# A change to a kernel

A Trainium2 kernel in raw Bass. Each change is traced through the code before it is run; then its result is given, and at the end why.

## The inputs

From the reference program:

~~~python
D_MODEL = 1024
BATCH = 1
SEQ = 512
DEPTH = 2
MIX_WIDTH = D_MODEL // 2
RET_HEADS = 4
RET_V_DIM = MIX_WIDTH // RET_HEADS
RET_QK_DIM = RET_V_DIM // 2
RET_CHUNK = 128
SC_WIDTH = MIX_WIDTH
SC_KERNEL = 3
CF_WIDTH = MIX_WIDTH
CF_KERNEL = 31
N_BRANCH = 3
D_FF = int(round(8 * D_MODEL / 3 / 256)) * 256
FFN_KERNEL = 3
ROPE_BASE = 10000.0
EPS = 1e-6
IN_SIZES = [RET_HEADS * RET_QK_DIM, RET_HEADS * RET_QK_DIM, MIX_WIDTH, MIX_WIDTH,
            SC_WIDTH, SC_WIDTH, SC_WIDTH, CF_WIDTH, CF_WIDTH, N_BRANCH * D_MODEL]
IN_WIDTH = sum(IN_SIZES)
CHUNK = 64
GM_WIDTH = 1024
GM_GROUPS = 4
GM_BLOCK = 128
MLA_HEADS = 8
MLA_NOPE = 128
MLA_ROPE = 64
MLA_VDIM = 128
MLA_QK_DIM = MLA_NOPE + MLA_ROPE
MLA_Q_RANK = 384
MLA_KV_RANK = 256
MLA_WIDTH = MLA_HEADS * MLA_VDIM
ROPE_THETA = 10000.0
Q_BLOCK = 128
LRU_WIDTH = 1280
LRU_BLOCKS = 16
LRU_BW = LRU_WIDTH // LRU_BLOCKS
LRU_C = 8.0
CONV_W = 4
N_IN = sum(IN_SIZES_2)
_drawn_inputs = setup_inputs
def setup_inputs(seed=0):
    out = dict(first_inputs(seed))
    for name, value in second_inputs(seed + 1).items():
        if name != "x":
            out[name + "_2"] = value
    return out
def setup_inputs(seed=0):
    import zlib
    import numpy as np
    out = dict(_drawn_inputs(seed))
    spreads = {}
    factors = {'cf_ln_b': 6.903,
     'pre_norm_g_2': 3.065,
     'gm_ln_g_2': 8.0,
     'gm_ln_b_2': 8.0,
     'gm_bs_2': 7.64,
     'mla_q_norm_g_2': 8.0,
     'mla_kv_norm_g_2': 8.0,
     'lru_conv_b_2': 22.772,
     'lru_b_a_2': 64.0,
     'lru_b_x_2': 64.0,
     'post_norm_g_2': 4.797}
    for name, (base, spread) in spreads.items():
        noise = np.random.default_rng([zlib.crc32(name.encode()), seed]).standard_normal(out[name].shape)
        drawn = base * np.exp(spread * noise) if base else spread * noise
        out[name] = __import__('jax').numpy.asarray(drawn.astype(out[name].dtype))
    for name, factor in factors.items():
        out[name] = (out[name] * factor).astype(out[name].dtype)
    return out
~~~

## The kernel

This version passes the check below. Parts that the changes do not touch are left out, as marked.

~~~python
from contextlib import ExitStack
import concourse.bass as bass
import numpy as np
from concourse import mybir
F32 = mybir.dt.float32
F32R = mybir.dt.float32r
ALU = mybir.AluOpType
ACT = mybir.ActivationFunctionType
AX_X = mybir.AxisListType.X
P = 128
S = 512
NT = S // P
# ... lines 13 to 19 left out
NF = 22
# ... lines 21 to 67 left out
        A, L = "w_in_2", l + 2
# ... lines 69 to 124 left out
    at, out = 0, {}
# ... lines 126 to 133 left out
NV = max(NV1, NV2)
CHUNKS = plan()
NAME = {name: c for c, (name, _) in enumerate(CHUNKS)}
WIDTH = [width(c) for c in CHUNKS]
NRAW, NSP, LA = 4, 4, 2
# ... lines 139 to 150 left out
EARLY = {0: ("0/ca0", "0/cb0", "0/ca1", "0/cb1"), 1: ("0/upg0", "0/upv0", "0/upg1", "0/upv1"),
# ... lines 152 to 162 left out
    def up(self, *events):
        self.n += self.step
        for e in events:
            Signal.value[e] = (self.sem, self.n)
        return self.sem, self.step
def at(*event):
    return Signal.value.get(event, (None, 0))
# ... lines 170 to 173 left out
    def wait_ge(self, sem, value):
        pass
# ... lines 176 to 178 left out
    def wait_ge(self, sem, value):
        assert sem is not None and value > 0, "a wait for what nothing signals"
        if self.past.get(id(sem), 0) < value:
            self.past[id(sem)] = value
            self.e.wait_ge(sem, value)
class Banks:
    def __init__(self):
        self.turn, self.held, self.tile, self.of = 0, set(), [None] * 8, {}
    def take(self, key, hold=False):
        while self.turn in self.held:
            self.turn = (self.turn + 1) % 8
        b = self.turn
        self.turn = (b + 1) % 8
        if hold:
            self.held.add(b)
        before, self.tile[b], self.of[key] = self.tile[b], key, b
        return b, before
    def let_go(self, key):
        self.held.discard(self.of[key])
    def take_from(self, key, old, hold=False):
# ... lines 199 to 201 left out
        before, self.tile[b], self.of[key] = self.tile[b], key, b
# ... lines 203 to 229 left out
    for L in (0, 1):
# ... lines 231 to 235 left out
    for L in (2, 3):
# ... lines 237 to 242 left out
FFN = (2, 4)
ROWS_T = {B: (24, (28, 29), (30, 31), 60) for B in (0, 1, 3)}
ROWS_T.update({B: (63, (60, 61), (67, 68), 62) for B in FFN})
ROWS_T.update({B: (32, (36, 37), (38, 39), 64) for B in (5, 6)})
ROWS_AT = {"y": 0, "new0": 1, "new1": 3, "x0": 5, "x1": 7, "turn0": 7, "turn1": 8, "lo0": 9, "lo1": 10}
# ... lines 248 to 258 left out
def build(nc, x_in, wst, vec, cst, tab, gmb, gains_in, out):
    ctx = ExitStack()
    with ctx:
# ... lines 262 to 268 left out
        X = sb("X", [P, 8 * S], F32)
# ... lines 270 to 272 left out
        vt = sb("vt", [P, 2, NV], F32)
# ... lines 274 to 276 left out
        ps = ctx.enter_context(nc.psum_tensor("ps", [P, 8, S], F32))
        ident, ones = ct[:, 0, :], ct[:, 1, :]
# ... lines 279 to 285 left out
        def F(i, n=1):
            return view("f", F32, i * S, n * S)
# ... lines 288 to 291 left out
        def xt(t, n):
            return X[:, (2 * t + n) * S:(2 * t + n + 1) * S]
# ... lines 294 to 296 left out
        def gain(B, norm, n):
            return F(ROWS_T[B][0], 4)[:, (2 * norm + n) * S:(2 * norm + n + 1) * S]
# ... lines 299 to 306 left out
        def stat(t):
            return small(4 + t)
# ... lines 309 to 320 left out
        def vec1(L, name, n=0):
            return vt[:, L % 2, V1[name] + n:]
        def vec2(L, name, n=0):
            return vt[:, L % 2, V2[name] + n:]
        s_raw = [sem(f"s_raw{i}") for i in range(NRAW)]
        s_out = sem("s_out")
        group_done = Signal(sem("s_group_done"))
        hi_cut, lo_cut = (Signal(sem(n)) for n in ("s_hi_cut", "s_lo_cut"))
        act_tile, act_hi, act_square = (Signal(sem(n)) for n in ("s_act_tile", "s_act_hi", "s_act_square"))
        dve_tile, dve_lo, dve_tap, dve_col = (Signal(sem(n)) for n in ("s_dve_tile", "s_dve_lo", "s_dve_tap",
# ... lines 331 to 337 left out
        def landed(name):
            if name not in loads:
                loads[name] = sem(f"s_{name}")
            Signal.value[("landed", name)] = (loads[name], 16)
            return loads[name], 16
# ... lines 343 to 345 left out
        def bank(key):
            return ps[:, banks.of[key], :]
        def tensor(e, w):
            def take(key, hold=False):
                b, before = banks.take(key, hold)
                if before is not None:
                    w.wait_ge(*at("free", before))
                return ps[:, b, :]
# ... lines 354 to 357 left out
            def mm(o, a, b, start, stop):
                return e.matmul(o, a, b, start=start, stop=stop, skip_group_check=True)
# ... lines 360 to 513 left out
            def gate_proj(L, b, g, p, ys, ready, first=0, kind="one"):
# ... lines 515 to 517 left out
                for j in range(8):
# ... lines 519 to 534 left out
                    else:
                        n = 8 if len(ys) == 8 else 5
                        o = None
                        for k0 in range(0, len(ys), n):
# ... lines 539 to 546 left out
                            last.then_inc(*group_done.up(("closed", NAME[name]), *ends))
            def mixer1(L):
# ... lines 549 to 556 left out
                for c in range(4):
                    slot(f"{L}/v{c}")
                    h, l = weights(f"{L}/v{c}")
                    for t in range(NT):
# ... lines 561 to 565 left out
                        if c == 3:
                            closes = (("closed", NAME[f"{L}/v3"]),) if t == NT - 1 else ()
                            last.then_inc(*group_done.up(("done", ("v", L, t)), *closes))
                        elif t == NT - 1:
                            last.then_inc(*group_done.up(("closed", NAME[f"{L}/v{c}"])))
                for h in range(4):
# ... lines 572 to 574 left out
                    for i in range(NT):
                        o = take(("qk", L, h, i))
                        mm(o[:, 0:S - P * i], F(50 + h // 2)[pr, i * P:(i + 1) * P], F(48 + h // 2)[pr, i * P:S], True,
                           True).then_inc(*group_done.up(("done", ("qk", L, h, i))))
# ... lines 579 to 586 left out
                    last.then_inc(*group_done.up(("done", ("o", L, h))))
# ... lines 588 to 603 left out
            def mixer2(L):
# ... lines 605 to 610 left out
                for p in range(2):
                    slot(f"{L}/qr{p}")
                    h, l = weights(f"{L}/qr{p}")
                    for j in range(2):
# ... lines 615 to 619 left out
                        last.then_inc(*group_done.up(("done", ("qr", L, 2 * p + j)), *closes))
                for n in range(2):
                    h, l = weights(f"{L}/vb{n}")
                    for t in range(NT):
# ... lines 624 to 630 left out
                        last.then_inc(*group_done.up(("done", ("vb", L, n, t)), *closes))
                def heads(h):
                    hi, lo = weights(f"{L}/qk{h}")
                    o = take(("qn", L, h))
                    group(o, hi, lo, [k * P for k in range(3)], qs).then_inc(*group_done.up(("done", ("qn", L, h))))
# ... lines 636 to 642 left out
                def scores(h):
# ... lines 644 to 648 left out
                    for i in range(NT):
# ... lines 650 to 654 left out
                        mm(o[:, 0:n], qr[:, b], kr_l[:, 0:n], False, True).then_inc(
                            *group_done.up(("done", ("s", L, h, i))))
                def turn(h):
                    for a, ms in enumerate(((0,), (1,), (2, 3))):
# ... lines 659 to 665 left out
                        last.then_inc(*group_done.up(("done", ("pt", L, h, a))))
                def values(h):
# ... lines 668 to 674 left out
                    last.then_inc(*group_done.up(("done", ("ob", L, h))))
                def last_gate(some):
# ... lines 677 to 681 left out
                    if some[-1] == 7:
                        last.then_inc(*group_done.up(("done", name), ("closed", NAME[name])))
# ... lines 684 to 696 left out
                for n in range(2):
                    o = [take(("va", L, n, t)) for t in range(NT)]
                    for c in range(4):
                        name = f"{L}/va{n}_{c}"
                        h, l = weights(name)
                        for t in range(NT):
# ... lines 703 to 708 left out
                            if c == 3:
                                last.then_inc(*group_done.up(("done", ("va", L, n, t)), *closes))
                            elif closes:
                                last.then_inc(*group_done.up(*closes))
# ... lines 713 to 715 left out
                for j in range(8):
# ... lines 717 to 721 left out
                    for b in range(NT):
                        w.wait_ge(*at("ln", L, b))
                        last = mm(o[:, b * P:(b + 1) * P], F(32 + 2 * b, 2)[:, j * P:(j + 1) * P],
                                  F(44)[:, (j // 2) * P:(j // 2 + 1) * P], True, True)
                    last.then_inc(*group_done.up(("done", ("mix", L, j))))
                gate_proj(L, "a", "a", "a", pair(16, 24, 8), ("a_lo", L))
                for hf in range(2):
                    for j in range(5 * hf, 5 * hf + 5):
                        tile(f"{L}/xc{j}", xs)
                    for j in range(5 * hf, 5 * hf + 5):
# ... lines 732 to 736 left out
                        o = take(("ra", L, j))
                        group(o, h, l, [k * P for k in range(len(ks))], xc).then_inc(
                            *group_done.up(("done", ("ra", L, j))))
                        o = take(("ri", L, j))
                        group(o, h, l, [(len(ks) + k) * P for k in range(len(ks))], xc).then_inc(
                            *group_done.up(("done", ("ri", L, j)), ("closed", NAME[f"{L}/lru{j}"])))
# ... lines 743 to 748 stand in the diff
            for L in (0, 1):
                mixer1(L)
                ffn(L)
            for L in (2, 3):
                mixer2(L)
        def scalar(e, w):
            cut_at = [0]
            def cut(upto):
                while cut_at[0] <= min(upto, len(CHUNKS) - 1):
                    c = cut_at[0]
                    cut_at[0] += 1
                    w.wait_ge(s_raw[c % NRAW], 16 * (c // NRAW + 1))
                    if c in KEPT:
                        w.wait_ge(*at(*KEPT_FROM[c]))
                    elif RING[c] >= NSP:
                        w.wait_ge(*at("closed", RING_AT[RING[c] - NSP]))
                    h, _ = split_at(c)
                    e.copy(h[:, 0:WIDTH[c]], raw[:, c % NRAW, 0:WIDTH[c]]).then_inc(*hi_cut.up(("hi", c)))
            def slot(name):
                cut(NAME[name] + LA)
                for step in BESIDE.get(NAME[name], ()):
                    small_step(*step)
            def small_step(what, L=None, i=None, j=None):
                if what == "tap" and i == 30:
                    w.wait_ge(*at("glu", L, j))
                    w.wait_ge(*at("landed", f"vec{L}"))
                    e.activation(F(20 + j), F(16 + j), ACT.Identity, bias=vec1(L, "cfb", j)[:, 0:1],
                                 scale=vec1(L, "cfw", 31 * j + 30)[:, 0:1]).then_inc(*act_tile.up(("tap", L, 30, j)))
                elif what == "ret_norm":
                    rs = small(2 + i % 2)
                    w.wait_ge(*at("r_shift", L, i))
                    for n in range(NT):
                        ts = slice(n * P, (n + 1) * P)
                        e.activation(F(40 + i)[:, ts], bank(("o", L, i))[:, ts], ACT.Identity, bias=rs[:, 4 + n:5 + n],
                                     scale=rs[:, n:n + 1]).then_inc(*act_tile.up(("r_norm", L, i, n), ("free", ("o", L, i))))
# ... lines 784 to 799 left out
                elif what == "n_squares":
                    tiles, acc, tmp = ((47, 48, 49), 61, (62, 63)) if i == "q" else ((50, 51), 67, (68,))
                    for n, f in enumerate(tiles):
                        w.wait_ge(*at("copied", L, f))
# ... lines 804 to 813 left out
            def squares(B, t, kind):
                for n in range(2):
                    key = ("y", B, t, n)
                    if kind == "y":
                        w.wait_ge(*at("done", key))
                    else:
                        w.wait_ge(*(at("x_new", B, t, n) if B else at("landed", f"x{t}")))
                    m = n + (0 if kind == "y" else 4)
                    if last_squares:
                        w.wait_ge(*at(*last_squares[0]))
                    last_squares[:] = [("squares", kind, B, t, n)]
                    e.activation(F(ROWS_T[B][3]), bank(key) if kind == "y" else xt(t, n), ACT.Square, scale=1.0 / 32,
                                 accum_out=stat(t)[:, m:m + 1]).then_inc(*act_square.up(("squares", kind, B, t, n)))
# ... lines 827 to 834 left out
            def copied(key, dst, event, *more):
                w.wait_ge(*at("done", key))
                for x in more:
                    w.wait_ge(*x)
                e.copy(dst, bank(key)).then_inc(*act_tile.up(event, ("free", key)))
            def boundary(B):
                L = LAYER[B]
                e0 = NAME[EARLY[B][0]] if B < 6 else len(CHUNKS)
                if B in FFN:
                    for k in range(NF):
                        slot(f"{L}/dn0_{k}")
                    for k in range(NF):
                        cut(min(NAME[f"{L}/dn1_{k}"] + LA, e0 - 1))
                        if k == ROWS_AT["y"]:
                            squares(B, 0, "y")
                            squares(B, 1, "y")
                        for t in range(2):
                            if k == ROWS_AT[f"new{t}"] + 1:
                                squares(B, t, "x")
                            if k == ROWS_AT[f"lo{t}"]:
# ... lines 855 to 862 stand in the diff
                    h_hi(B, 3)
                    cut(e0 + 5)
                    return
                for c, n in WO:
                    cut(min(NAME[f"{L}/wo{c}{n}"] + LA, e0))
                squares(B, 0, "y")
                squares(B, 1, "y")
                if B < 6:
                    squares(B, 0, "x")
                    squares(B, 1, "x")
                squares(B, 2, "y")
                if B == 6:
                    squares(B, 3, "y")
                    return
                h_hi(B, 0)
                cut(e0 + 1)
                squares(B, 2, "x")
                h_hi(B, 1)
                cut(e0 + 3)
                squares(B, 3, "y")
# ... lines 883 to 954 left out
            def ffn(L):
                for j in range(22):
                    for m, nm in enumerate(("upg", "upv")):
                        key = f"{L}/{nm}{j}"
                        slot(key)
                        w.wait_ge(*at("done", key))
                        if j > 2:
                            w.wait_ge(*at("f_lo", L, j - 3))
# ... lines 963 to 972 stand in the diff
                    hi_part(q, R(16 + j), at("f_out", L, j), ("f_hi", L, j))
                boundary(2 * L + 2)
            def mixer2(L):
                u = small(0)[:, 0:10]
                w.wait_ge(*at("landed", f"vec{L}"))
# ... lines 978 to 980 left out
                for j in range(3):
                    copied(f"{L}/cq{j}", F(47 + j), ("copied", L, 47 + j))
                for j in range(2):
                    slot(f"{L}/ckv{j}")
                    copied(f"{L}/ckv{j}", F(50 + j), ("copied", L, 50 + j))
                slot(f"{L}/kr")
                copied(f"{L}/kr", F(57), ("to_rotate", L, 4))
# ... lines 988 to 1131 left out
                        e.activation(r, r, ACT.Sqrt, scale=-1.0, bias=1.0).then_inc(*act_tile.up(("mult", L, j)))
# ... lines 1133 to 1143 left out
                            root(t)
                        last = ts
                    for x in last:
                        c_part(x)
                def cut_merged(j):
# ... lines 1149 to 1154 stand in the diff
            h_hi(0, 0)
            h_hi(0, 1)
            squares(0, 2, "x")
            cut(1)
            squares(0, 3, "x")
            cut(2)
            h_hi(0, 2)
            h_hi(0, 3)
            cut(3)
# ... lines 1164 to 1168 left out
        def vector(e, w):
            cut_at = [0]
            def cut(upto):
                while cut_at[0] <= min(upto, len(CHUNKS) - 1):
                    c = cut_at[0]
                    cut_at[0] += 1
                    w.wait_ge(*at("hi", c))
                    h, l = split_at(c)
                    e.tensor_tensor(l[:, 0:WIDTH[c]], raw[:, c % NRAW, 0:WIDTH[c]], h[:, 0:WIDTH[c]].bitcast(F32),
                                    ALU.subtract).then_inc(*lo_cut.up(("lo", c)))
# ... lines 1179 to 1185 left out
            def col(key, n, D, q, event):
                w.wait_ge(*at("done", key))
                e.tensor_scalar(q[:, 0:n], bank(key)[:, 0:n], 1.0 / D, EPS, ALU.mult, ALU.add).then_inc(
                    *dve_col.up(event, ("free", key)))
            def small_step(what, L=None, i=None, j=None):
                if what == "tap" and i < 30:
# ... lines 1192 to 1194 left out
                    e.scalar_tensor_tensor(out=C, in0=F(16 + j)[:, 0:S - s], scalar=vec1(L, "cfw", 31 * j + i)[:, 0:1],
                                           in1=C, op0=ALU.mult, op1=ALU.add).then_inc(*dve_tap.up(("tap", L, i, j)))
                elif what == "ret_norm":
# ... lines 1198 to 1208 left out
                    e.tensor_scalar(mv[:, 8:12], both[:, 1, :], EPS, None, ALU.add).then_inc(
# ... lines 1210 to 1218 left out
                elif what == "ln_centre":
                    key = ("lnm", L)
                    w.wait_ge(*at("done", key))
                    for j in range(4):
                        e.scalar_tensor_tensor(out=F(20 + j), in0=bank(key), scalar=-1.0 / 512, in1=F(20 + j),
                                               op0=ALU.mult, op1=ALU.add).then_inc(
# ... lines 1225 to 1227 left out
                elif what == "ln_out":
# ... lines 1229 to 1231 left out
                    e.scalar_tensor_tensor(out=C, in0=C, scalar=vec1(L, "lng", i)[:, 0:1], in1=bank(key), op0=ALU.mult,
                                           op1=ALU.mult).then_inc(*dve_tile.up(("ln_scaled", L, i), ("free", key)))
                    w.wait_ge(*at("ln_gate", L, i))
                    e.scalar_tensor_tensor(out=q, in0=C, scalar=vec1(L, "lnb", i)[:, 0:1], in1=q, op0=ALU.add,
                                           op1=ALU.mult).then_inc(*dve_tile.up(("ln_silu", L, i)))
# ... lines 1237 to 1239 left out
                elif what == "n_apply":
                    key = ("nrow", L, i)
                    n, src, hi, lo, tmp, gain = (3, 47, 32, 35, (64, 65, 66), "qg") if i == "q" else \
# ... lines 1243 to 1250 left out
                elif what == "layer_norm":
# ... lines 1252 to 1259 left out
                    e.tensor_scalar(mv[:, 2:3], mv[:, 1:2], EPS, None, ALU.add).then_inc(
                        *dve_col.up(("col", "va", L, i)))
                    w.wait_ge(*at("landed", f"ln{L - 2}0"))
                    e.scalar_tensor_tensor(out=vv, in0=vv, scalar=mv[:, 0:1], in1=F(40, 2), op0=ALU.subtract,
                                           op1=ALU.mult).then_inc(*dve_tile.up(("va_gain", L, i)))
                    w.wait_ge(*at("root", "va", L, i))
                    w.wait_ge(*at("va_gain", L, i))
                    w.wait_ge(*at("landed", f"ln{L - 2}1"))
                    e.scalar_tensor_tensor(out=vv, in0=vv, scalar=mv[:, 3:4], in1=F(42, 2), op0=ALU.mult,
                                           op1=ALU.add).then_inc(*dve_tile.up(("ln", L, i)))
            def mean(B, t, kind):
                m = 0 if kind == "y" else 4
# ... lines 1272 to 1291 stand in the diff
                    e.scalar_tensor_tensor(out=F(H[n]), in0=xt(t, n), scalar=stat(t)[:, 7:8], in1=gain(B, 1, n), op0=ALU.mult,
                                           op1=ALU.mult).then_inc(*dve_tile.up(("h_out", B, t, n)))
            def h_lo(B, t):
                for a in range(2):
                    key = ("tr", B, t, a)
                    w.wait_ge(*at("h_hi", B, t, a))
                    e.tensor_tensor(parts(1, t, a), turned(key), parts(0, t, a).bitcast(F32), ALU.subtract).then_inc(
                        *dve_lo.up(("h_lo", B, t, a), ("free", key)))
            def boundary(B):
                L = LAYER[B]
                e0 = NAME[EARLY[B][0]] if B < 6 else len(CHUNKS)
                if B in FFN:
                    for k in range(NF):
                        slot(f"{L}/dn0_{k}")
                    for k in range(NF):
                        cut(min(NAME[f"{L}/dn1_{k}"] + LA, e0 - 1))
                        if k == ROWS_AT["y"]:
                            mean(B, 0, "y")
# ... lines 1310 to 1315 stand in the diff
                            if k == ROWS_AT[f"x{t}"]:
# ... lines 1317 to 1346 stand in the diff
                mean(B, 0, "x")
                h_out(B, 0)
# ... lines 1349 to 1354 stand in the diff
                h_lo(B, 1)
                mean(B, 2, "x")
# ... lines 1357 to 1362 stand in the diff
                h_lo(B, 2)
                h_out(B, 3)
                h_lo(B, 3)
                cut(e0 + 5)
            def gate_proj(L, b, g, p, first=0, kind="one", cut_merged=None):
                if first == 0:
# ... lines 1369 to 1371 left out
                for j in range(8):
# ... lines 1373 to 1382 left out
                    e.tensor_tensor(F(M + j) if begins else q, q, bank(key), ALU.mult).then_inc(
                        *dve_tile.up(("free", key), *events))
# ... lines 1385 to 1388 left out
            def swapped(L, r, sin):
                q = F(SWAP_T[L // 2][r])
                w.wait_ge(*at("swap", L, r))
                w.wait_ge(*at("landed", f"sin{L}"))
                e.tensor_tensor(q, q, F(sin), ALU.mult).then_inc(*dve_tile.up(("sin", L, r)))
            def mixer1(L):
# ... lines 1395 to 1406 left out
                for h in range(4):
# ... lines 1408 to 1414 left out
                    w.wait_ge(*at("landed", f"dec{L}{h}"))
                    if h > 1:
                        w.wait_ge(*at("done", ("o", L, h - 2)))
                    for i in range(NT):
                        n, key = S - P * i, ("qk", L, h, i)
                        w.wait_ge(*at("done", key))
                        e.tensor_tensor(scored(h % 2)[:, TRI[i]:TRI[i] + n], bank(key)[:, 0:n], F(54 + h)[:, 0:n],
                                        ALU.mult).then_inc(*dve_tile.up(("decayed", L, h, i), ("free", key)))
                    if h > 1:
                        small_step("ret_out", L, h - 2)
                for j in range(4):
# ... lines 1426 to 1432 left out
                    for s in (1, 2):
                        w.wait_ge(*at("sc_tap", L, j, s - 1))
                        e.scalar_tensor_tensor(out=u[:, s:S], in0=q[:, 0:S - s],
                                               scalar=vec1(L, "scw", 3 * j + 2 - s)[:, 0:1], in1=u[:, s:S],
                                               op0=ALU.mult, op1=ALU.add).then_inc(*dve_tap.up(("sc_tap", L, j, s)))
# ... lines 1438 to 1440 left out
                    e.tensor_tensor(u, u, bank(f"{L}/sb{j}"), ALU.mult).then_inc(
                        *dve_tile.up(("scb", L, j), ("free", f"{L}/sb{j}")))
# ... lines 1443 to 1449 left out
            def ffn(L):
                for j in range(22):
                    for m, nm in enumerate(("upg", "upv")):
                        key = f"{L}/{nm}{j}"
                        slot(key)
                        q = F(60 + 3 * (j % 3) + m)
                        for s in (1, 2):
                            w.wait_ge(*at("f_tap", L, j, m, s - 1))
                            e.scalar_tensor_tensor(out=q[:, s:S], in0=bank(key)[:, 0:S - s],
# ... lines 1459 to 1468 stand in the diff
                    e.tensor_tensor(q, q, F(61 + 3 * (j % 3)), ALU.mult).then_inc(*dve_tile.up(("f_out", L, j)))
                    lo_part(q, R(16 + j), R(38 + j), at("f_hi", L, j), ("f_lo", L, j))
                boundary(2 * L + 2)
            def mixer2(L):
# ... lines 1473 to 1482 left out
                e.tensor_scalar(d, u, 2.0, None, ALU.add).then_inc(*after())
# ... lines 1484 to 1491 left out
                for odd in (15, 13, 11, 9, 7, 5, 3):
                    inc = after()
                    e.scalar_tensor_tensor(out=pp, in0=pp, scalar=1.0 / odd, in1=z2, op0=ALU.add, op1=ALU.mult).then_inc(*inc)
                inc = after()
                e.scalar_tensor_tensor(out=pp, in0=pp, scalar=1.0, in1=z, op0=ALU.add, op1=ALU.mult).then_inc(*inc)
# ... lines 1497 to 1499 left out
                e.scalar_tensor_tensor(out=d, in0=pp, scalar=2.0, in1=d, op0=ALU.mult, op1=ALU.add).then_inc(*inc)
# ... lines 1501 to 1507 left out
                def gate_head(h):
                    key, z = f"{L}/zb{h}", F(ZB_AT[h])
                    w.wait_ge(*at("z_tanh", L, h))
                    e.scalar_tensor_tensor(out=z, in0=z, scalar=1.0, in1=bank(key), op0=ALU.add, op1=ALU.mult).then_inc(
# ... lines 1512 to 1547 left out
                def scores(h):
                    mx, rs = small(2 * (h % 2)), small(2 * (h % 2) + 1)
                    for i in range(NT):
# ... lines 1551 to 1553 left out
                        e.memset(o[0:64, i * P + 64:(i + 1) * P], -1e30).then_inc(*dve_tile.up(("s_mask", L, h, i)))
# ... lines 1555 to 1561 left out
                    e.reciprocal(rs[:, 4:8], rs[:, 0:4]).then_inc(*dve_tile.up(("s_recip", L, h)))
# ... lines 1563 to 1594 left out
                w.wait_ge(*at("landed", f"ws{L - 2}0"))
# ... lines 1596 to 1603 left out
                for j in range(8):
# ... lines 1605 to 1610 left out
                    w.wait_ge(*at("landed", f"ws{L - 2}1"))
                    if j > 2:
                        w.wait_ge(*at("a_hi", L, j - 3))
                    e.tensor_tensor(q[:, :].rearrange("p (b i) -> p b i", b=NT),
                                    bank(key)[:, :].rearrange("p (b i) -> p b i", b=NT), bs, ALU.add).then_inc(
# ... lines 1616 to 1624 left out
                for hf in range(2):
                    for t in range(5):
# ... lines 1627 to 1630 left out
                        for s in (1, 2, 3):
                            w.wait_ge(*at("xc_tap", L, j, s - 1))
                            e.scalar_tensor_tensor(out=x_[:, s:S], in0=o[:, 0:S - s],
                                                   scalar=vec2(L, "cw", 4 * j + 3 - s)[:, 0:1], in1=x_[:, s:S],
                                                   op0=ALU.mult, op1=ALU.add).then_inc(
                                *dve_tap.up(("xc_tap", L, j, s), ("free", key)))
                        lo_part(x_, R(21 + t), R(26 + t), at("xc_hi", L, j), ("xc_lo", L, j))
                    def gates(t):
# ... lines 1639 to 1643 left out
                        e.tensor_scalar(r, r, 1.0, None, ALU.min).then_inc(*dve_tile.up(("a2_min", L, j)))
                        e.scalar_tensor_tensor(out=q, in0=q, scalar=1.0, in1=F(16 + t), op0=ALU.add,
                                               op1=ALU.mult).then_inc(*dve_tile.up(("ix", L, j)))
# ... lines 1647 to 1652 left out
                    def scan(t):
# ... lines 1654 to 1660 left out
                        e.tensor_tensor_scan(q, a_, r, 0.0, ALU.mult, ALU.add).then_inc(*dve_tile.up(("c_scan", L, j)))
                        w.wait_ge(*at("c_scan", L, j))
                        e.scalar_tensor_tensor(out=q, in0=q, scalar=0.5, in1=z, op0=ALU.mult, op1=ALU.mult).then_inc(
                            *dve_tile.up(("c_out", L, j)))
# ... lines 1665 to 1676 left out
                        last = ts
                    for x in last:
                        c_part(x)
                def cut_merged(j):
                    lo_part(F(56 + j), R(16 + j), R(24 + j), at("m_hi", L, j), ("m_lo", L, j))
# ... lines 1682 to 1692 stand in the diff
            mean(0, 2, "x")
            h_out(0, 2)
            cut(2)
            mean(0, 3, "x")
            h_out(0, 3)
            h_lo(0, 2)
            h_lo(0, 3)
            cut(3)
# ... lines 1701 to 1705 left out
        def gpsimd(e, w):
# ... lines 1707 to 1710 left out
            def small_step(what, L=None, i=None, j=None):
# ... lines 1712 to 1720 left out
                elif what == "ln_sum":
# ... lines 1722 to 1725 left out
                    e.tensor_tensor(acc, F(20), F(21), ALU.add).then_inc(*pool_sum.up(("ln_sum2", L)))
                    w.wait_ge(*at("ln_sum2", L))
                    e.tensor_tensor(acc, acc, F(22), ALU.add).then_inc(*pool_sum.up(("ln_sum3", L)))
                    w.wait_ge(*at("ln_sum3", L))
                    e.tensor_tensor(acc, acc, F(23), ALU.add).then_inc(*pool_sum.up(("ln_sum", L)))
                elif what == "ln_centre":
                    for j in (1, 2, 3):
# ... lines 1733 to 1735 left out
                        e.tensor_tensor(F(62), F(62), F(62 + j), ALU.add).then_inc(*pool_sum.up(("ln_added", L, j)))
                elif what == "ln_root":
                    root(small(0), small(1), NT, at("col", "ln", L), ("root", "ln", L))
                elif what == "n_squares":
                    acc, tmp = (61, (62, 63)) if i == "q" else (67, (68,))
                    for n, t in enumerate(tmp):
# ... lines 1742 to 1744 left out
                        e.tensor_tensor(F(acc), F(acc), F(t), ALU.add).then_inc(
# ... lines 1746 to 1754 left out
            def roots(B, *which):
                for kind, t in which:
                    m = 2 if kind == "y" else 6
                    root(stat(t)[:, m:m + 1], stat(t)[:, m + 1:m + 2], 1, at("mean", kind, B, t), ("root", kind, B, t))
            def roped(L, r, cos):
                t, q = F(ROPE_T[L // 2][r]), F(SWAP_T[L // 2][r])
                w.wait_ge(*at("landed", f"cos{L}"))
# ... lines 1762 to 1765 left out
                e.tensor_tensor(q if L < 2 else t, t, q, ALU.add).then_inc(*pool_tile.up(("roped", L, r)))
            def gains(B):
                w.wait_ge(*at("f_lo", LAYER[B], NF - 1) if B in FFN else at("done", ("pr", LAYER[B], 2 if B < 5 else "c", 7)))
                e.dma_start(F(ROWS_T[B][0], 4), gains_in[B]).then_inc(*landed(f"gain{B}"))
            def boundary(B):
                gains(B)
                roots(B, ("y", 0), ("y", 1))
# ... lines 1773 to 1784 stand in the diff
                for j in range(8):
                    w.wait_ge(*at("prod", L, b, j))
                    w.wait_ge(*at("sum", L, before, j))
                    events = (("gated", L, b, j), ("sum", L, b, j)) + ((("merged", L, j),) if b in (2, "c") else ())
                    e.tensor_tensor(F(M + j), F(M + j), gate_at(L, b, j), ALU.add).then_inc(*pool_sum.up(*events))
            def mixer1(L):
                if L:
                    w.wait_ge(*at("done", ("y", 2, 3, 1)))
                for i in range(2):
                    e.dma_start(F(52 + i), tab[:, i * S:(i + 1) * S]).then_inc(*landed(f"{('cos', 'sin')[i]}{L}"))
                for h in range(4):
                    e.dma_start(F(54 + h), tab[:, (2 + h) * S:(3 + h) * S]).then_inc(*landed(f"dec{L}{h}"))
                e.dma_start(vt[:, 1 - L, :], vec[L + 1]).then_inc(*landed(f"vec{L + 1}"))
# ... lines 1798 to 1813 left out
            def mixer2(L):
                w.wait_ge(*at("done", ("y", L + 2, 3, 1)))
                w.wait_ge(*at("x_new", L + 2, 3, 1))
                for i in range(2):
                    e.dma_start(F(59 + i), tab[:, i * S:(i + 1) * S]).then_inc(*landed(f"{('cos', 'sin')[i]}{L}"))
                if L == 2:
                    e.dma_start(vt[:, 1, :], vec[3]).then_inc(*landed("vec3"))
# ... lines 1821 to 1827 left out
                for i in range(2):
                    e.dma_start(F(40 + 2 * i, 2), gmb[L - 2, :, 2 * i * S:(2 * i + 2) * S]).then_inc(
                        *landed(f"ln{L - 2}{i}"))
                for i in range(2):
                    e.dma_start(F(44 + i), gmb[L - 2, :, (4 + i) * S:(5 + i) * S]).then_inc(*landed(f"ws{L - 2}{i}"))
                for i in range(4):
                    small_step("layer_norm", L, i)
                for j in range(8):
                    q, q2 = F(49 + j % 3), F(52 + j % 2)
                    w.wait_ge(*at("u_mix", L, j))
                    w.wait_ge(*at("za_silu", L, j))
                    e.tensor_tensor(q, q, q2, ALU.mult).then_inc(*pool_tile.up(("a_prod", L, j)))
# ... lines 1840 to 1846 stand in the diff
                ffn(L)
# ... lines 1848 to 1857 stand in the diff
                for i in range(4):
                    e.dma_start(q[32 * i:32 * i + 32, :], t[32 * (i ^ 1):32 * (i ^ 1) + 32, :]).then_inc(
                        *swap_done[r].up(*((("swap", L, r),) if i == 3 else ())))
            for c in range(len(CHUNKS)):
                if c >= NRAW:
                    w.wait_ge(*at("lo", c - NRAW))
# ... lines 1864 to 1873 stand in the diff
        for s in signals:
            s.n = 0
        banks.__init__()
        for program, engine in programs:
            program(engine, Waits(engine))
# ... lines 1879 to 1927 left out
    after = [None] + [a[n][l] for l in range(2) for n in ("norm_mix_post", "norm_ffn_post")] + list(a["post_norm_g_2"])
    before = [a[n][l] for l in range(2) for n in ("norm_mix_pre", "norm_ffn_pre")] + list(a["pre_norm_g_2"]) + [None]
    for B in range(7):
# ... lines 1931 to 1948 left out
def kernel(**inputs):
# ... lines 1950 to 1952 left out
    cst, tab = constants()
# ... lines 1954 to 1969 left out
~~~

## The check

Each version is built for the chip and then run in the instruction-level simulator with its race detector on. The run must end, and the outputs must be finite and agree with the reference within bounds. A version can fail by a data race, a semaphore race, a deadlock, NaN or inf, wrong values, a read of memory that it has not written, or a refusal by the build. The simulator fills memory that was never written with NaN and refuses most reads of bytes that still belong to an earlier tile.

## Change 1, to the kernel above

~~~diff
--- before.py
+++ after.py
@@ -743,6 +743,11 @@
                         tile(f"{L}/zc{j}", xs)
                 gate_proj(L, "c", "c", "c", pair(32, 42, 10), ("c_lo", L))
                 boundary(L + 3, pair(16, 24, 8))
+            w.wait_ge(*at("landed", "cst"))
+            w.wait_ge(*at("landed", "gain0"))
+            for n in range(2):
+                o = take(("gain", n))
+                mm(o, ones, F(ROWS_T[0][0], 2)[:, n * S:(n + 1) * S], True, True).then_inc(*group_done.up(("done", ("gain", n))))
             turn_rows(0, 0)
             turn_rows(0, 1)
             after(0, ("e0", "e1", "t2", "t3", "e2", "e3"))
@@ -855,8 +860,8 @@
                                 h_hi(B, t)
                     squares(B, 2, "y")
                     cut(e0 + 2)
+                    squares(B, 2, "x")
                     squares(B, 3, "y")
-                    squares(B, 2, "x")
                     cut(e0 + 3)
                     squares(B, 3, "x")
                     h_hi(B, 2)
@@ -963,10 +968,7 @@
                         e.activation(F(60 + 3 * (j % 3) + m), bank(key), ACT.Copy,
                                      scale=vec1(L, "fcw", 3 * (22 * m + j) + 2)[:, 0:1]).then_inc(
                             *act_tile.up(("f_tap", L, j, m, 0)))
-                    if j < 2:
-                        cut(NAME[f"{L}/upg3"] + j)
-                    if j == NF - 1:
-                        cut(NAME[f"{L}/dn0_3"])
+                        cut(NAME[key] + NSP)
                     w.wait_ge(*at("f_tap", L, j, 0, 2))
                     q = F(62 + 3 * (j % 3))
                     e.activation(q, F(60 + 3 * (j % 3)), ACT.Sigmoid).then_inc(*act_tile.up(("f_gate", L, j)))
@@ -1149,6 +1151,8 @@
                     hi_part(F(56 + j), R(16 + j), at("merged", L, j), ("m_hi", L, j), at("done", ("ri", L, 9)))
                 gate_proj(L, "c", "c", "c", cut_merged=cut_merged)
                 boundary(L + 3)
+            for n in range(2):
+                copied(("gain", n), gain(0, 1, n), ("gain0", n))
             for t in range(2):
                 squares(0, t, "x")
             cut(0)
@@ -1272,20 +1276,25 @@
                 w.wait_ge(*at("squares", kind, B, t, 1))
                 e.tensor_scalar(stat(t)[:, m + 2:m + 3], stat(t)[:, m:m + 1], stat(t)[:, m + 1:m + 2], EPS, ALU.add,
                                 ALU.add).then_inc(*dve_col.up(("mean", kind, B, t)))
+            def gained(B, t):
+                T = ROWS_T[B][1]
+                w.wait_ge(*at("landed", f"gain{B}"))
+                for n in range(2):
+                    key = ("y", B, t, n)
+                    w.wait_ge(*at("done", key))
+                    e.tensor_tensor(F(T[n]), gain(B, 0, n), bank(key), ALU.mult).then_inc(
+                        *dve_tile.up(("y_gained", B, t, n), ("free", key)))
             def renew(B, t):
                 T = ROWS_T[B][1]
                 w.wait_ge(*at("root", "y", B, t))
-                w.wait_ge(*at("landed", f"gain{B}"))
                 for n in range(2):
-                    key = ("y", B, t, n)
-                    e.scalar_tensor_tensor(out=F(T[n]), in0=bank(key), scalar=stat(t)[:, 3:4], in1=gain(B, 0, n), op0=ALU.mult,
-                                           op1=ALU.mult).then_inc(*dve_tile.up(("y_out", B, t, n), ("free", key)))
-                    w.wait_ge(*at("y_out", B, t, n))
-                    e.tensor_tensor(xt(t, n), xt(t, n), F(T[n]), ALU.add).then_inc(*dve_tile.up(("x_new", B, t, n)))
+                    w.wait_ge(*at("y_gained", B, t, n))
+                    e.scalar_tensor_tensor(out=xt(t, n), in0=F(T[n]), scalar=stat(t)[:, 3:4], in1=xt(t, n), op0=ALU.mult,
+                                           op1=ALU.add).then_inc(*dve_tile.up(("x_new", B, t, n)))
             def h_out(B, t):
                 H = ROWS_T[B][2]
                 w.wait_ge(*at("root", "x", B, t))
-                w.wait_ge(*at("landed", f"gain{B}"))
+                w.wait_ge(*(at("landed", f"gain{B}") if B else at("gain0", 1)))
                 for n in range(2):
                     if t:
                         w.wait_ge(*at("done", ("tr", B, t - 1, n)))
@@ -1310,6 +1319,7 @@
                             mean(B, 1, "y")
                         for t in range(2):
                             if k == ROWS_AT[f"new{t}"]:
+                                gained(B, t)
                                 renew(B, t)
                             if k == ROWS_AT[f"new{t}"] + 1:
                                 mean(B, t, "x")
@@ -1317,30 +1327,35 @@
                                 h_out(B, t)
                             if k == ROWS_AT[f"lo{t}"]:
                                 h_lo(B, t)
+                    gained(B, 2)
                     mean(B, 2, "y")
                     cut(e0)
                     renew(B, 2)
+                    gained(B, 3)
+                    mean(B, 2, "x")
                     cut(e0 + 1)
                     mean(B, 3, "y")
-                    mean(B, 2, "x")
                     cut(e0 + 2)
                     renew(B, 3)
                     h_out(B, 2)
                     mean(B, 3, "x")
+                    cut(e0 + 3)
                     h_out(B, 3)
-                    cut(e0 + 3)
                     h_lo(B, 2)
                     h_lo(B, 3)
                     cut(e0 + 5)
                     return
                 for c, n in WO:
                     cut(min(NAME[f"{L}/wo{c}{n}"] + LA, e0))
+                gained(B, 0)
                 mean(B, 0, "y")
                 mean(B, 1, "y")
                 renew(B, 0)
+                gained(B, 1)
                 renew(B, 1)
                 if B == 6:
                     for t in (2, 3):
+                        gained(B, t)
                         mean(B, t, "y")
                         renew(B, t)
                     return
@@ -1349,6 +1364,7 @@
                 mean(B, 1, "x")
                 h_lo(B, 0)
                 h_out(B, 1)
+                gained(B, 2)
                 mean(B, 2, "y")
                 cut(e0 + 1)
                 renew(B, 2)
@@ -1357,6 +1373,7 @@
                 cut(e0 + 2)
                 h_out(B, 2)
                 cut(e0 + 3)
+                gained(B, 3)
                 mean(B, 3, "y")
                 renew(B, 3)
                 mean(B, 3, "x")
@@ -1459,10 +1476,7 @@
                                                    scalar=vec1(L, "fcw", 3 * (22 * m + j) + 2 - s)[:, 0:1],
                                                    in1=q[:, s:S], op0=ALU.mult, op1=ALU.add).then_inc(
                                 *dve_tap.up(("f_tap", L, j, m, s), ("free", key)))
-                    if j < 2:
-                        cut(NAME[f"{L}/upg3"] + j)
-                    if j == NF - 1:
-                        cut(NAME[f"{L}/dn0_3"])
+                        cut(NAME[key] + NSP)
                     q = F(62 + 3 * (j % 3))
                     w.wait_ge(*at("f_gate", L, j))
                     w.wait_ge(*at("f_prod", L, j))
@@ -1682,11 +1696,12 @@
                 gate_proj(L, "c", "c", "c", cut_merged=cut_merged)
                 boundary(L + 3)
             e.memset(half, -0.5).then_inc(*dve_col.up(("half",)))
-            for t in range(2):
-                mean(0, t, "x")
+            e.memset(F(ROWS_T[0][0], 2), 0.0).then_inc(*dve_tile.up(("gain0_empty",)))
+            mean(0, 0, "x")
             h_out(0, 0)
+            mean(0, 1, "x")
+            h_out(0, 1)
             cut(0)
-            h_out(0, 1)
             h_lo(0, 0)
             h_lo(0, 1)
             cut(1)
@@ -1773,12 +1788,7 @@
                 if B == 6:
                     roots(B, ("y", 2), ("y", 3))
                     return
-                roots(B, ("x", 0), ("x", 1), ("y", 2))
-                if B in FFN:
-                    roots(B, ("y", 3), ("x", 2))
-                else:
-                    roots(B, ("x", 2), ("y", 3))
-                roots(B, ("x", 3))
+                roots(B, ("x", 0), ("x", 1), ("y", 2), ("x", 2), ("y", 3), ("x", 3))
             def add_gated(L, b, cut_merged=False):
                 M = 48 if L < 2 else 56
                 before = {1: 0, 2: 1, "a": "b", "c": "a"}[b]
@@ -1840,7 +1850,8 @@
                 add_gated(L, "a")
                 add_gated(L, "c")
                 boundary(L + 3)
-            e.dma_start(F(ROWS_T[0][0], 4)[:, 2 * S:4 * S], gains_in[0, :, 2 * S:4 * S]).then_inc(*landed("gain0"))
+            w.wait_ge(*at("gain0_empty"))
+            e.dma_start(F(ROWS_T[0][0], 2)[0:1, :], gains_in[0, 0:1, 2 * S:4 * S]).then_inc(*landed("gain0"))
             roots(0, ("x", 0), ("x", 1), ("x", 2), ("x", 3))
             for L in (0, 1):
                 mixer1(L)
@@ -1848,10 +1859,11 @@
             for L in (2, 3):
                 mixer2(L)
         def sync(e, w):
+            def rows_in(i):
+                e.dma_start(X[:, 2 * i * S:(2 * i + 2) * S], x_in[:, 2 * i * S:(2 * i + 2) * S]).then_inc(*landed(f"x{i}"))
             e.dma_start(ct[:, :, :].rearrange("p a b -> p (a b)"), cst).then_inc(*landed("cst"))
-            for i in range(4):
-                e.dma_start(X[:, 2 * i * S:(2 * i + 2) * S], x_in[:, 2 * i * S:(2 * i + 2) * S]).then_inc(*landed(f"x{i}"))
-            e.dma_start(vt[:, 0, :], vec[0]).then_inc(*landed("vec0"))
+            rows_in(0)
+            rows_in(1)
             def swap(L, r):
                 t, q = F(ROPE_T[L // 2][r]), F(SWAP_T[L // 2][r])
                 w.wait_ge(*at("to_rotate", L, r))
@@ -1864,10 +1876,16 @@
                 for L, r in SWAP_AT.get(c, ()):
                     swap(L, r)
                 e.dma_start(raw[:, c % NRAW, 0:WIDTH[c]], wst[c, :, 0:WIDTH[c]]).then_inc(s_raw[c % NRAW], 16)
+                if c == 1:
+                    rows_in(2)
+                    rows_in(3)
+                if c == NRAW - 1:
+                    e.dma_start(vt[:, 0, :], vec[0]).then_inc(*landed("vec0"))
             for t in range(NT):
-                w.wait_ge(*at("x_new", 6, t, 1))
-                e.dma_start(out[:, 2 * t * S:(2 * t + 2) * S], X[:, 2 * t * S:(2 * t + 2) * S]).then_inc(s_out, 16)
-            w.wait_ge(s_out, 16 * NT)
+                for n in range(2):
+                    w.wait_ge(*at("x_new", 6, t, n))
+                    e.dma_start(out[:, (2 * t + n) * S:(2 * t + n + 1) * S], xt(t, n)).then_inc(s_out, 16)
+            w.wait_ge(s_out, 32 * NT)
         programs = ((tensor, nc.tensor), (scalar, nc.scalar), (vector, nc.vector), (gpsimd, nc.gpsimd), (sync, nc.sync))
         for program, _ in programs:
             program(Dry(), DryWaits())
~~~

### Trace

1. Hunks in order.
 - Tensor start: two banks for `("gain", n)`, `ones` against `F(24,2)`.
 - Scalar FFN boundary: `squares(B,2,"x")` goes before `squares(B,3,"y")`.
 - Scalar and vector `ffn`: `cut(NAME[key] + NSP)` replaces two conditional cuts.
 - Scalar start: copies the gain banks to `gain(0,1,n)`.
 - Vector: new `gained` (y bank times gain into `F(T[n])`, raises `free`); `renew` reads `F(T[n])`; `h_out` for B=0 waits on `gain0`.
 - Vector boundary: `gained` calls placed, `mean(B,2,"x")` and `cut(e0+3)` moved.
 - Vector start: memset of `F(24,2)`, reordered h_out.
 - Gpsimd: root order, one-row gain DMA.
 - Sync: x and vec0 loads moved, output in eight DMAs.

2. Start-up gain: is every byte that the matmul reads written? `e.memset(F(ROWS_T[0][0], 2), 0.0)` fills `F(24)` and `F(25)` on 128 partitions. Gpsimd waits `gain0_empty`, then fills partition 0 with 1024 values, signalling `landed("gain0")`. Tensor waits for `cst` and `gain0`, and the DMA wait carries the memset order along. `ones.T @ rows` puts row 0 on all partitions; `ln_centre` scales a bank by `-1.0 / 512`, which fits a matrix of ones. The host packing is left out, so equality of the rows of `gains_in` rests on the columns being a per-feature gain.

3. Does the copy overwrite its source? `gain(0,1,n)` is `F(24,4)[:, (2+n)*S:...]`, that is tiles 26 and 27, while the matmul reads 24 and 25. The copy waits on `done` and raises `free`. `h_out(0,t)` waits `at("gain0", 1)`, the second of two increments on the scalar queue, so both halves are written. This holds.

4. Start order on vector: `h_out(0,1)` needs `done` of `("tr",0,0,n)`, which needs `h_out(0,0)`, issued before it. It comes ahead of `cut(0)`, and a transpose of `h_out` data needs no chunk. Scalar issues the squares of tiles 0 and 1 before `cut(0)`. No cycle appears.

5. `cut(NAME[key] + NSP)`: could scalar stall on its own ring? For key c, chunk c+4 needs raw slot c%4, free at `lo(c)`. Vector's `slot(key)` looks ahead LA=2, so `lo(c)` precedes it. The ring slot needs an entry four places back closed, at latest c, and scalar has already waited `done` for key. Scalar needs nothing from vector's current j before this cut. With dn0 directly after, the last key upv21 reaches dn0_3, as the removed `cut(NAME[f"{L}/dn0_3"])` did.

6. FFN tail ordering. Scalar: squares 2y, cut to e0+2, 2x, 3y, cut e0+3, 3x. Vector: gained 2, mean 2y, cut e0, renew 2, gained 3, mean 2x, cut e0+1, mean 3y, cut e0+2, renew 3, h_out 2, mean 3x, cut e0+3. Gpsimd roots: y2, x2, y3, x3, matching the means. Chunk e0+2 needs `lo(e0-2)`, already cut by the loop up to e0-1. Each wait points at an earlier instruction of the other queue; tensor's boundary is left out. On the printed lines there is no deadlock.

7. `F(T[n])` reuse: `gained(B,3)` overwrites the tiles that `renew(B,2)` read. Both are vector instructions; the queue is strict FIFO, and the overwrite is a write after a read. The next read, in `renew`, waits `y_gained`. Operands: `gained` has one PSUM input, `renew` none. Both are legal.

8. What did the removed form wait for before reading the y bank? `renew` began with `w.wait_ge(*at("root", "y", B, t))`. The root follows `mean`, which follows `squares(B,t,"y")` on scalar. Scalar's Square reads `bank(key)` for the same key, so vector's read of the bank, and its `free`, came after scalar's read.

 Now `gained` waits only `landed gain{B}` and `done key`. Does an earlier `mean` on vector still give the order? In the FFN loop, k=0 runs `mean(B,0,"y")` and `mean(B,1,"y")`, and gained 0 and 1 come at k=1 and k=3: ordered. In the mixers `gained(B,1)` follows `mean(B,1,"y")`: ordered.

9. The other calls. In mixer boundaries (first B=1) the text is `gained(B, 0)` then `mean(B, 0, "y")`. Scalar's `squares(B, 0, "y")` follows the same WO cuts and waits only `done key` and the previous square. So once `done ("y",1,0,0)` arrives, with `gain1` landed, vector and scalar may both read all 128 partitions of that one bank, with no semaphore between them. The same holds for `gained(B,2)` and `gained(B,3)` there, and for `gained(B,2)` at FFN boundaries.

 The Trainium skill's page on PSUM says that ScalarE and VectorE on one bank and quadrant at once raise PSUM_COLLISION, reads against reads included, and that semaphores must guard by bank. Being only reads therefore does not clear it.

10. Does `free` also mislead tensor? Only `gained` raises `("free", key)` for y now, and `take` waits just that. At the FFN tail, vector issues `gained(B,3)` right after `renew(B,2)`, while scalar first does two squares of 2x and only then reads y3. The y3 banks are thus announced free before scalar's `squares(B,3,"y")` reads them. A tensor group started there would overwrite under scalar. Which key next takes those banks is in left-out lines, and one needing `h_out(B,2)` would be ordered by `renew(B,3)`. This second form stays possible, not shown.

11. Remaining places. Sync output: eight DMAs of 16 give 128, equal to `32 * NT`. `vec0` is issued at c=3, before any `lo` wait, and x2 and x3 after c=1; consumers wait on `landed`.

12. Weighing: step 9 is the first fault, met at B=1, where the gain DMA is issued after the last gate projection and both engines wait for the same `done`. Step 10 adds a possible overwrite. Values would otherwise agree, since the reassociated product is the same. What could still let it pass is a detector that tolerates two reads of one bank together with a safe bank turn in the left-out tensor lines. The forecast is an unordered PSUM bank access.

Verdict before the run: it fails with a data race (chance of passing: 36 in 100).

### Result

The version failed with a data race.

~~~text
PsumBankConflict: PSUM bank conflict (core 0): Activation READ(ps) and the earlier DVE READ(ps) both use PSUM bank 5, partitions 0-31, and nothing orders them: the earlier instruction is DVE instruction #365 and engine Activation is only synchronized with DVE instructions through #362.
Prior Instruction I-21526 : DVE TensorTensor wait:S[s_group_done]>=121 out=[dt.float32@f14336_512_159_set:[[512, 128], [1, 512]]] in=[dt.float32@f12288_2048_142_set:[[2048, 128], [1, 512]], dt.float32@ps_set+2560:[[4096, 128], [1, 512]]] op=AluOpType.mult  update:S[s_dve_tile]++1
Current Instruction I-17566 : ACT Activation wait:S[s_act_square]>=8 out=[dt.float32@f30720_512_59_set:[[512, 128], [1, 512]], dt.float32@sm_set+64:[[160, 128], [1, 1]]] in=[dt.float32@ps_set+2560:[[4096, 128], [1, 512]], 0, 0.03125, 0] func=ActivationFunctionType.Square  update:S[s_act_square]++1
~~~

## Trying a fix

Step 9 found this: DVE #365 (in the message I-21526) is `gained(1, 0)` reading PSUM bank 5, and I-17566 is the Square of `squares(1, 0, "y")`. `gained` has to wait for that Square, which mends every call and step 10's early `free`.

~~~diff
--- before.py
+++ after.py
@@ -1283,4 +1283,5 @@
                     key = ("y", B, t, n)
                     w.wait_ge(*at("done", key))
+                    w.wait_ge(*at("squares", "y", B, t, n))
                     e.tensor_tensor(F(T[n]), gain(B, 0, n), bank(key), ALU.mult).then_inc(
                         *dve_tile.up(("y_gained", B, t, n), ("free", key)))
~~~

Each vector read of a y bank, and its `free`, now follows scalar's Square of that bank. The new risk is a cycle at the FFN tail: `gained(B, 3)` waits for scalar's `cut(e0 + 2)` and 2x squares, but these need only `renew(B, 2)` and chunks cut before it. Elsewhere `mean` waits for the same squares anyway. What remains is a later fault in left-out bank turns, tile reuse or the earlier cuts, which this early stop could hide; a pass is likelier. Chance of passing: 79 in 100.

The patched version failed with a data race.

~~~text
RaceCondition: Single-core race (core 0)
WRITE(f14336_512_159) without proper synchronization with prior op READ(f14336_512_159) which is DVE instruction #369, but this WRITE is only synchronized with DVE instructions through #367.
Prior Instruction I-21536 : DVE TensorScalarPtr wait:S[s_dve_tile]>=86 out=[dt.float32@X_set:[[4096, 128], [1, 512]]] in=[dt.float32@f14336_512_159_set:[[512, 128], [1, 512]], dt.float32@sm_set+67:[[160, 128], [1, 1]], dt.float32@X_set:[[4096, 128], [1, 512]]] op0=AluOpType.mult reverse0=False op1=AluOpType.add reverse1=False apply_transpose=False is_tensor_scalar_addr=False is_scalar_tensor_tensor=True is_tensor_tensor_scan=False negate_second_output=False  update:S[s_dve_tile]++1
[cut]
~~~

### A second try, on top of the first

The first fault is gone: the bank conflict no longer appears, and a race that it hid now shows. DVE #369 is the n = 0 `scalar_tensor_tensor` of `renew(1, 0)`, reading tile 28 (14336 = 28 * 512). The message is cut before the writer, which by the code is `gained(1, 1)` filling `F(T[0])`. Counting from `gained(1, 0)` at #365 and #366, #367 is the mean that `root` answers, so queue order alone covers #369, against step 7. The removed `y_out` wait of `renew` had counted the earlier read of that tile on `s_dve_tile`; moving the product into `gained` lost it. The repair must wait for `x_new` of row t - 1 before each overwrite. Inside `gained` it covers every call, at mixer and FFN boundaries alike.

~~~diff
--- before.py
+++ after.py
@@ -1284,4 +1284,6 @@
                     w.wait_ge(*at("done", key))
                     w.wait_ge(*at("squares", "y", B, t, n))
+                    if t:
+                        w.wait_ge(*at("x_new", B, t - 1, n))
                     e.tensor_tensor(F(T[n]), gain(B, 0, n), bank(key), ALU.mult).then_inc(
                         *dve_tile.up(("y_gained", B, t, n), ("free", key)))
~~~

Each overwrite of `F(T[n])` now follows the completed read in `renew(B, t - 1)`, which vector issued earlier at every call, so no cycle arises. The first `gained` at an FFN boundary meets tile 61, read by `f_out` of j = 21, but `landed` of the gain DMA follows `f_lo` of that j. Tiles 36 and 37 at B = 5 and 6 rest on left-out lines, as do the wider cuts in `ffn`; a third hidden race is the main doubt. Chance of passing: 78 in 100.

The patched version passed the check.

The run confirms that no race is left between `gained`, the Squares and `renew`; the patched version was not run on a chip. The first wait cures a fault that a chip can meet. The second gives the overwrite the order that the check asks for; no run shown here tells whether a chip would go wrong without it. The kept wait for `done` is implied by the Square. At the FFN tail vector now waits for `squares(B, 3, "y")` before `mean(B, 2, "x")` and `cut(e0 + 1)`, though neither needs that Square; placing `gained(B, 3)` after that cut would take the wait off both, but was not run. The guesses about left-out lines were not tested alone.

## Why change 1 failed

The Trainium skill's PSUM page gives the first rule: ScalarE and VectorE reads of one bank and quadrant at once raise `PSUM_COLLISION`, and the readers mostly get wrong data. On a chip this could happen whenever the reads overlap.

Before the change, `renew` read the bank only after `at("root", "y", B, t)`. That root follows `mean`, which waits for the squares.

The second message gives the other rule: for the check, queue order between two vector compute instructions does not order a write after an earlier read of the same tile. The overwrite must follow a wait from which the read's completion follows, directly or through another engine, or an explicit drain.

The trace in hindsight. Step 9 decided the case, with `gained(B, 0)` before `mean(B, 0, "y")` at B=1, read against read. One part of it is false: `gained(B,2)` at B=1, 3 and 5 is ordered, because vector's `h_lo(B, 0)` comes before it and waits for `h_hi(B, 0)`, which scalar issues after `squares(B, 2, "y")`. Among the mixers the claim holds for `gained(B,2)` only at B=6. Its list also leaves out `gained(B,3)` at FFN boundaries, whose read is equally unordered with `squares(B, 3, "y")`; step 10 reaches that pair only as an early `free`.

Step 7 is false for the check where it lets the FIFO queue order the overwrite of `F(T[n])` after the read in `renew`. The second run reports that pair, which the first fault had hidden, and the patched version adds the wait on `x_new`.

The first result settles step 12's doubt: the detector does report two reads of one bank. Step 10's overwrite was not shown by a run. The patched version lacks it, because `gained` raises `free` only after the Square of that bank. Steps 4, 5 and 6 rest partly on left-out transposes, the vector `slot` and tensor's boundary.

To carry over. When a PSUM read is moved ahead of a step whose wait came through another engine's read of the same bank, list the waits that went with the old place and check that the two readers are still ordered. Two reads by ScalarE and VectorE of one bank and quadrant must be ordered by semaphores, directly or through another engine. Check tile reuse in the same way: a removed wait may also have ordered an overwrite after a read on the same engine.
